# A change to a kernel

A Trainium2 kernel in raw Bass. Each change is traced through the code before it is run; then its result is given, and at the end why.

## The inputs

From the reference program:

~~~python
D_MODEL = 1024
BATCH = 1
SEQ = 256
DEPTH = 2
CTX_LEN = 256
GRID_W = 64
MLA_HEADS = 8
MLA_NOPE = 64
MLA_ROPE = 32
MLA_V = 64
MLA_QK = MLA_NOPE + MLA_ROPE
Q_LORA = 768
KV_LORA = 256
NA_HEADS = 8
NA_DIM = 64
NA_KH = 8
NA_KW = 16
D_FF = 4 * D_MODEL
N_BRANCH = 2
ROPE_BASE = 10000.0
ROPE_PAIRS = MLA_ROPE // 4
EPS = 1e-6
Q_BLOCK = 128
OFF_CQ = N_BRANCH * D_MODEL
OFF_CKV = OFF_CQ + Q_LORA
OFF_KR = OFF_CKV + KV_LORA
OFF_NA = OFF_KR + MLA_ROPE
IN_COLS = OFF_NA + 3 * NA_HEADS * NA_DIM
N_MEM = 256
GROUP_WIDTH = 512
D_MIX = 4 * GROUP_WIDTH
NORM_EPS = 1e-6
RET_HEADS = 4
RET_HEAD_DIM = 128
RET_CHUNK = 128
SSD_HEADS = 8
SSD_HEAD_DIM = 64
SSD_GROUPS = 2
SSD_STATE = 128
SSD_CONV = 4
SSD_CHUNK = 128
SSD_BC = SSD_GROUPS * SSD_STATE
SSD_CONV_DIM = GROUP_WIDTH + 2 * SSD_BC
SSD_NORM_GROUP = GROUP_WIDTH // SSD_GROUPS
DT_MIN = 1e-3
DT_MAX = 1e-1
A_INIT_MIN = 1.0
A_INIT_MAX = 16.0
SB_HEADS = 4
SB_HEAD_DIM = 128
SB_BLOCK = 128
MEM_HEADS = 4
MEM_HEAD_DIM = 128
def setup_inputs(seed=0):
    out = dict(first_inputs(seed))
    for name, value in second_inputs(seed + 1).items():
        if name != "x":
            out[name + "_2"] = value
    return out
def setup_inputs(seed=0):
    import zlib
    import numpy as np
    out = dict(_drawn_inputs(seed))
    spreads = {}
    factors = {'g_qa': 8.0,
     'g_mla_q': 8.0,
     'g_mla_k': 8.0,
     'g_na_q': 8.0,
     'g_na_k': 8.0,
     'rpb': 8.0,
     'pre_norm_g_2': 2.781,
     'post_norm_g_2': 4.782,
     'conv_b_2': 4.294,
     'd_skip_2': 200.0,
     'ssd_norm_g_2': 18.338,
     'mem_norm_g_2': 8.0}
    for name, (base, spread) in spreads.items():
        noise = np.random.default_rng([zlib.crc32(name.encode()), seed]).standard_normal(out[name].shape)
        drawn = base * np.exp(spread * noise) if base else spread * noise
        out[name] = jnp.asarray(drawn.astype(out[name].dtype))
    for name, factor in factors.items():
        out[name] = (out[name] * factor).astype(out[name].dtype)
    return out
~~~

## The kernel

This version passes the check below. Parts that the changes do not touch are left out, as marked.

~~~python
from contextlib import ExitStack
import numpy as np
import concourse.bass as bass
from concourse import mybir
F32 = mybir.dt.float32
ALU = mybir.AluOpType
ACT = mybir.ActivationFunctionType
AXX = mybir.AxisListType.X
P = 128
D, L, T, TC = 1024, 2, 256, 256
KT = D // P
TT = T + TC
QL, KVL, NH, NOPE, ROPE, VD = 768, 256, 8, 64, 32, 64
# ... lines 14 to 16 left out
EPS = 1e-6
# ... lines 18 to 20 left out
GRID, KW, KH = 64, 16, 8
NEG = -1e30
AHEAD = 3
VALUES_AT = (1, 4, 5)
QUAD = (0, 2, 1, 3)
LINE = 128
HALF = 8
TURN_BANKS, VALUE_BANKS, GATE_BANKS = (0, 1, 2, 3, 4), (5,), (6, 7)
LATE_BANKS = (0, 1, 2, 3, 4, 5)
QUERY_BANKS, LATENT_BANKS, QUERY_TILES = (1, 4), (2,), (None, (0,), (3,), (5,), (6,), (7,))
FILL_FROM, FILL_STEPS = (34, 18), (4, 2)
GATES = [4, 5, 6, 7, 0, 1, 2, 3] + list(range(8, 16))
ADA = 24
FIRST = 8
# ... lines 35 to 38 left out
GROUP = 3
# ... lines 40 to 44 left out
SMALL, SMALL_RAW, SMALL_HI = 1024, 6, 4
# ... lines 46 to 53 left out
def weight_entries():
    out = []
    late = [2 * FIRST]
    def add(key, src, l, k0, nk, cols):
        out.append((key, src, l, k0, nk, cols))
        if l == 0 and src != "w_ada":
            for _ in range(AFTER.get((key[0], *key[2:]), 0)):
                j = late[0]
                late[0] += 1
                add(("row", 0, j), "w_ada", 0, 0, KT, range(P * j, P * j + P))
    def halves(key, src, l, nk, cols):
        for a in range(2):
            add((*key, a), src, l, P * (nk // 2) * a, nk // 2, cols)
# ... lines 67 to 118 left out
    for l in range(L):
# ... lines 120 to 123 left out
        for n, i in enumerate(GATES):
            c0 = (O_RG, O_Z, O_SG, O_MG)[i // 4] + P * (i % 4)
            add(("gate", l, i), "w_in_2", l, 0, KT, range(c0, c0 + P))
            if n == 7:
                memory("memk", l, 3)
            if n == 13 and l == 0:
# ... lines 130 to 137 stand in the diff
            for i in range(3):
                memory("memk", l + 1, i)
            memory("memv", l + 1, 0)
    return out
def kind(key):
    return 1 if key[0] in SPLIT else 2 if key[0] in PLAIN2 else 3 if key[0] in SPLIT2 else None
def head_tile(gname, u):
    return (2 * (u // 4) + u % 2, u // 2 % 2) if gname[0] == "n" else divmod(u, 2)
def weight_chunks():
    chunks, place = [], {}
    for e in weight_entries():
        size = e[4] * len(e[5])
        if (not chunks or chunks[-1][1] + size > (SMALL if kind(e[0]) > 1 else SLOT)
# ... lines 151 to 156 left out
def ring_slots(chunks):
    out, small, held, big, pairs = [], {}, [], {}, {}
    for i, (entries, _) in enumerate(chunks):
# ... lines 160 to 165 left out
        elif new:
            small = {a: (-1, None if not i else big[a // 2][0]) for a in range(SMALL_RAW)}
            held = [pairs[0][0] if i else None] * SMALL_HI
            hi = -1
# ... lines 170 to 178 left out
        if kd == 3:
            hi = (hi + 1) % SMALL_HI
# ... lines 181 to 185 left out
def columns(sizes):
    at, out = 0, {}
# ... lines 188 to 191 left out
PARAMS, NPARAMS = columns([
# ... lines 193 to 199 left out
def program(nc, dram, numbers):
    chunks, place = weight_chunks()
    ctx = ExitStack()
    with ctx:
# ... lines 204 to 211 left out
        def signal(name, *key, by=1):
            s = sem(name)
            count[name] += by
            assert (name, *key) not in seen, (name, *key)
            seen[(name, *key)] = count[name]
            return s, by
        def event(name, *key):
            assert not numbers or (name, *key) in numbers, (name, *key)
            return sem(name), numbers.get((name, *key), 1)
        def buffers(ring_name, items):
            rings[ring_name], freed[ring_name] = items, [None] * len(items)
        def take(eng, ring_name, key, until, among=None):
            places = among or range(len(rings[ring_name]))
            s = places[turn.get((ring_name, among), 0) % len(places)]
            turn[ring_name, among] = turn.get((ring_name, among), 0) + 1
            if freed[ring_name][s] is not None:
                eng.wait_ge(*event(*freed[ring_name][s]))
            freed[ring_name][s] = until
            seen[("slot", ring_name, key)] = s
            return rings[ring_name][s]
# ... lines 232 to 235 left out
        def bank(key):
            return given("bank", key)
        buffers("bank", [ctx.enter_context(nc.psum_tensor(f"bank{i}", [P, 512], F32)) for i in range(BANKS)])
# ... lines 239 to 243 left out
        wide = sb("wide", [P, 16384 + 2 * HALF])
# ... lines 245 to 247 left out
        sq_all = sb("sq", [P, 4, TT])
# ... lines 249 to 255 left out
        par = sb("par", [P, NPARAMS])
# ... lines 257 to 272 left out
        probT = sb("probT", [P, 2, 4, T])
        stat = sb("stat", [P, 4, 4])
# ... lines 275 to 296 left out
        y2_hi = part("y2_hi", [P, 16, T], yT_at + 4 * HALF)
        probT_pair = [probT, nc.alloc_sbuf_tensor_at("probT1", [P, 2, 4, T], F32, offset=rs_at)]
        y2_lo = [part("y2_lo0", [P, KT, TT], x_at), part("y2_lo1", [P, KT, T], wide_at + 4 * (2048 + 2 * HALF))]
# ... lines 300 to 329 left out
        ident, ones, pair, eps, one = c("ident"), c("ones"), c("pair"), c("eps"), c("one")
        cq = lowrank[:, 0:3072].rearrange("p (k t) -> p k t", k=6)
        ckv = lowrank[:, 3072:4096].rearrange("p (k t) -> p k t", k=2)
        bias = lowrank[:, :].rearrange("p (q h k) -> p q h k", q=2, h=NH)
# ... lines 334 to 342 left out
        ada = wide[:, 0:16384].rearrange("p (j k c) -> p j k c", j=FIRST, k=KT)
        c_diag = lowrank[:, 0:2 * D]
        c_flat = c_rows[:, :, :].rearrange("p s k -> p (s k)")
        mv = wide[:, 12288:14336].rearrange("p (t e) -> p t e", t=4)
        nv = wide[:, 14336:16384].rearrange("p (t e) -> p t e", t=4)
        heads1 = {"mq": mq, "mk": mk, "nq": nq, "nk": nk, "cq": cq, "ckv": ckv}
        x2 = x[:, :, TC:TT]
        h2 = h[:, :, 0:T]
        mem = c_rows[:, :, :].rearrange("p s (k t) -> p (s k) t", t=T)
        memn = {"memn": x[:, :, 0:T], "memn_h": h[:, :, T:TT]}
        at = 2048 + 2 * HALF
        conv_in = wide[:, at:at + 8 * T].rearrange("p (i t) -> p i t", i=8)
        at += 8 * T
# ... lines 356 to 361 stand in the diff
        for name in ("rv", "sv", "memv", "xs"):
            vals2[name] = wide[:, at:at + 1024].rearrange("p (t e) -> p t e", t=2)
            at += 1024
        assert at <= 16384 + 2 * HALF
        gate = yT_all[:, HALF:HALF + KT * TT].rearrange("p (k t) -> p k t", t=T)
        yo = probT[:, :, :, :].rearrange("p a k t -> p (a k) t")
        du = prob_all[:, :, :].rearrange("p a t -> p (a t)")[:, 0:2 * W2].rearrange("p (a w) -> p a w", a=2)
        cbm = prob_all[:, :, :].rearrange("p a t -> p (a t)")[:, 2 * W2:4 * W2].rearrange("p (a w) -> p a w", a=2)
        rope_tmp = probT[:, 0, 0:2, :]
        work_all = probT[:, :, :, :].rearrange("p a k t -> p (a k t)")[:, 512:512 + 4 * W2]
        raw_all = probT[:, :, :, :].rearrange("p a k t -> p (a k t)")
        buffers("raw", [raw_all[:, TT * i:TT * i + TT] for i in range(4)])
        buffers("work", [work_all[:, W2 * i:W2 * i + W2] for i in range(4)])
        buffers("sb_abs", [cbm[:, i, :] for i in range(2)])
# ... lines 376 to 381 stand in the diff
            return y2_lo[0][:, k, 0:T] if k < 8 else y2_lo[1][:, k - 8, :]
        def c2(name):
            return con2[:, CONST2[name][0]:CONST2[name][1]]
# ... lines 385 to 423 left out
        def _(pe):
            used = {"chunk": -1, "open": set()}
            def next_bank(*key, until, among=None):
                return take(pe, "bank", key, until, among)
# ... lines 428 to 435 left out
            def split_weights(key):
                i, off, nk, w = place[key]
                piece = (i, half_of(key)) if slots[i][0] == 1 else (i,)
                if piece != used["chunk"]:
                    used["chunk"] = piece
                    pe.wait_ge(*event("w_lo", *piece))
                used["open"].add(piece)
                if slots[i][0] == 3:
                    both = small_hi[:, slots[i][3], :], small_lo[:, slots[i][1], :]
                else:
                    both = [w_parts[slots[i][3]][:, a, :] for a in range(2)]
                return [v[:, off:off + nk * w].rearrange("p (k w) -> p k w", k=nk) for v in both]
# ... lines 448 to 459 left out
            def full(ins, *key, more=False):
                ins.then_inc(*signal("psum_full", *key))
                for piece in used["open"]:
                    seen[("chunk_used", *piece)] = ("psum_full", *key)
                if not more:
                    used["open"] = set()
            def half_full(ins, *key):
                i = place[key][0]
                ins.then_inc(*signal("half_used", *key))
                seen[("chunk_used", i)] = ("half_used", *key)
                used["open"].discard((i,))
# ... lines 471 to 494 left out
            def half_tile(done, n, a, hi, lo, *key):
                ps = next_bank(*key, n, a, until=(done, *key[1:], n, a))
                full(split_linear(ps[:, 0:T], (*key, n), hi[:, :, cut[a]], lo[:, :, cut[a]], None), *key, n, a,
                     more=(a, n) != (1, KT - 1))
# ... lines 499 to 516 left out
            def nv_tile(l, i, t):
                ps = next_bank("nv", l, i, t, until=("v_copied", "nv", l, i, t))
                for a in range(2):
                    w = split_weights(("nv", l, i, a))
                    for k in range(4):
                        hi, lo = (v[:, 4 * a + k, P * t:P * t + P] for v in (h_hi1, h_lo1))
# ... lines 523 to 526 left out
            def split_values(name, l, lw, i):
                banks = [next_bank(name, l, i, t, until=("v_copied", name, l, i, t)) for t in range(2)]
                for a in range(2):
                    w = split_weights((name, lw, i, a))
                    for t in range(2):
                        for k in range(4):
                            hi, lo = (v[:, 4 * a + k, P * t:P * t + P] for v in (h2_hi, h2_lo))
# ... lines 534 to 598 left out
            def turn_modulation(l, j):
                ps = next_bank("adaT", l, j, until=("mod", l, j))
                row = given("tmp", ("ada", l, j))
# ... lines 602 to 628 left out
            for l in range(L):
# ... lines 630 to 634 left out
                banks = [next_bank("cq", l, i, until=(copied_by("cq", l), "cq", l, i)) for i in range(GROUP)]
# ... lines 636 to 706 left out
                for i in range(6):
                    g, part_of = divmod(i, 3)
                    by = ("q_added", l, 2 * g + 1) if part_of == 0 else ("roped", "mq", l, 4 * g + 2 * part_of - 1)
# ... lines 710 to 756 left out
                def gate_step(i):
# ... lines 758 to 763 left out
                    at = KT // FILL_STEPS[l]
# ... lines 765 to 775 left out
                banks = [next_bank("out", l, n, until=("x_attn", l, n)) for n in range(2)]
# ... lines 777 to 790 left out
                for g in range(NG):
                    if g == 0:
                        banks = [next_bank("ff1", l, n, until=("relu", l, n)) for n in range(2)]
# ... lines 794 to 837 left out
            for lw in range(L):
# ... lines 839 to 847 left out
                banks = [next_bank(name, l, i, until=(freed_by[name], name, l, i)) for name, i in PROJ2[0:2]]
# ... lines 849 to 924 left out
                def sb_tail(v):
                    pe.wait_ge(*event("sb_softplus", l, v))
                    ps = next_bank("sbT", l, v, until=("sb_tail", l, v), among=LATE_BANKS)
                    s = given("sq", ("sb", l, v))
# ... lines 929 to 931 left out
                def sb_value(hd):
# ... lines 933 to 935 left out
                    ps = next_bank("sbY", l, hd, until=("gated", l, 8 + hd), among=LATE_BANKS)
                    mm = causal_product(ps, vals2["sv"][:, :, P * hd:P * hd + P], given("work", ("sb_logit", l, hd)))
                    full(mm, "sbY", l, hd)
                def ret_mean(hd):
# ... lines 940 to 945 stand in the diff
                    ret_mean(hd)
                gate_tile(12)
                sb_tail(0)
                sb_tail(1)
# ... lines 950 to 955 stand in the diff
                if lw == 0:
                    memory_values(l, 0, 0, LATE_BANKS)
                sb_tail(2)
# ... lines 959 to 965 stand in the diff
                    hd, qt = divmod(u, 2)
                    pe.wait_ge(*event("copied2", "mq", l, hd))
                    pe.wait_ge(*event("copied2", "memk", l, hd))
                    return pe.matmul(ps[:, 0:T], heads2["mq"][:, hd, P * qt:P * qt + P], heads2["memk"][:, hd, :],
                                     start=True, stop=True)
                def mem_value(ps, hd):
                    for k in range(2):
                        pe.wait_ge(*event("v_copied", "memv", l, hd // 2, k))
                        mm = pe.matmul(ps[:, 0:T], vals2["memv"][:, k, P * hd:P * hd + P], probT[:, hd % 2, k, :],
                                       start=k == 0, stop=k == 1)
                    return mm
                def mem_gate(u):
                    if u in (1, 3):
                        gate_tile(14 + u // 2)
                    if u in (4, 7):
                        memory_values(l, 1, u // 7, LATE_BANKS)
                def output_half(ps, n, a):
                    w = split_weights(("out2", lw, n, a))
                    for k in range(8):
                        if n == 0:
                            pe.wait_ge(*event("y2_lo", l, 8 * a + k))
                        hi, lo = y2_hi[:, 8 * a + k, :], y2_rest(8 * a + k)
                        pe.matmul(ps[:, 0:T], w[0][:, k, :], hi, start=8 * a + k == 0, stop=False)
                        pe.matmul(ps[:, 0:T], w[0][:, k, :], lo, start=False, stop=False)
                        mm = pe.matmul(ps[:, 0:T], w[1][:, k, :], hi, start=False, stop=8 * a + k == 15)
                    if a == 0:
# ... lines 992 to 1000 stand in the diff
                        output_half(ps, n, 0)
                    output_half(ps, n, 1)
# ... lines 1003 to 1012 left out
        def _(sp):
            sp.dma_start(par[:, :], dram["par"]).then_inc(*signal("par_in", by=16))
            sp.dma_start(con[:, :], dram["con"]).then_inc(*signal("con_in", by=16))
            def first_chunk(j, after=None):
                if after is not None:
                    sp.wait_ge(*event(f"{'ada' if after in COLUMN_CHUNKS else 'rows'}_in{after}", after))
                name = f"ada_in{j}" if j in COLUMN_CHUNKS else f"rows_in{j}"
                sp.dma_start(ada[:, j, :, :], dram["ada"][j]).then_inc(*signal(name, j, by=16))
            def first_x(a, after):
                sp.wait_ge(*event(f"{'ada' if after in COLUMN_CHUNKS else 'rows'}_in{after}", after))
                half = slice(KT // 2 * a, KT // 2 * a + KT // 2)
                sp.dma_start(x[:, half, :], dram["x"][:, half, :]).then_inc(*signal(f"x_in{a}", by=16))
            at = [0]
            def weight_chunk(i):
                size = chunks[i][1]
                kd, slot, old, _, _ = slots[i]
                for j in old:
                    if slots[j][0] == 1:
                        sp.wait_ge(*event("w_lo", j, 1))
                    else:
                        sp.wait_ge(*event(*chunk_used(j)))
                to = small if kd > 1 else ring
                sp.dma_start(to[:, slot, 0:size], dram["w"][at[0]:at[0] + P * size].rearrange("(p s) -> p s", p=P)).then_inc(*signal(loaded(i), i, by=16))
                at[0] += P * size
# ... lines 1037 to 1044 left out
            for i in range(GROUP):
                weight_chunk(i)
            first_chunk(1, 3)
# ... lines 1048 to 1056 stand in the diff
                pool.wait_ge(*event("psum_full", "mv", l, 0, 3))
                pool.dma_start(bias[:, :, :, :], dram["bias"][l]).then_inc(*signal("bias_in", l, by=16))
                for b in range(ROWS, 48 if l == 0 else 0):
# ... lines 1060 to 1063 left out
                    pool.dma_start(prob_all[:, 2 * (b % 2):2 * (b % 2) + 2, :].rearrange("p a t -> p (a t)"),
                                   dram["rows0"][b - ROWS]).then_inc(*signal(f"rows0_in{b % 2}", b, by=16))
                for j in range(ADA if l == 0 else 0):
# ... lines 1067 to 1069 left out
                        pool.wait_ge(*event("row_used", 1, 2 * j - 3))
                    pool.dma_start(rows1[:, j % 2, :], dram["rows"][j]).then_inc(*signal(f"rows1_in{j % 2}", j, by=16))
            pool.wait_ge(*event("row_used", 1, 47))
# ... lines 1073 to 1078 stand in the diff
                r = take(act, "rs", (name, l), used)[0:rows, 0:w]
                act.wait_ge(*event("psum_full", "ss", name, l))
                act.activation(r, bank(("ss", name, l))[0:rows, 0:w], ACT.Ln, bias=eps[0:rows, :], scale=1.0 / n).then_inc(*signal("rs_log", name, l))
                act.wait_ge(*event("rs_log", name, l))
                act.activation(r, r, ACT.Exp, scale=-0.5).then_inc(*signal("rs", name, l))
            def square(name, l, k, n, src, rows=slice(0, P), kr=False):
# ... lines 1085 to 1087 left out
                s = take(act, "sq", (name, l, k), until)
# ... lines 1089 to 1091 left out
                act.activation(s[rows, 0:src.shape[-1]], src, ACT.Square).then_inc(*signal("squared", name, l, k))
            def half_square(name, l, k, a, done):
                s = take(act, "sq", (name, l, k), ("psum_full", "ss", name, l, 1)) if a == 0 else given("sq", (name, l, k))
                act.wait_ge(*event(*done, k, a))
                act.activation(s[:, cut[a]], x[:, k, cut[a]], ACT.Square).then_inc(*signal("squared", name, l, k, a))
            def half_rms(name, l, a, used):
                r = (take(act, "rs", (name, l), used) if a == 0 else given("rs", (name, l)))[:, cut[a]]
                act.wait_ge(*event("psum_full", "ss", name, l, a))
                act.activation(r, bank(("ss", name, l, a))[:, 0:T], ACT.Ln, bias=eps, scale=1.0 / D).then_inc(*signal("rs_log", name, l, a))
                act.wait_ge(*event("rs_log", name, l, a))
                act.activation(r, r, ACT.Exp, scale=-0.5).then_inc(*signal("rs", name, l, a))
# ... lines 1103 to 1112 left out
            def copy_values(name, l, i, t, dst, src_key):
                act.wait_ge(*event("psum_full", *src_key))
                act.activation(dst, bank(src_key)[:, 0:dst.shape[-1]], ACT.Copy).then_inc(*signal("v_copied", name, l, i, t))
            def modulation(l, j):
                row = take(act, "tmp", ("ada", l, j), ("psum_full", "adaT", l, j))
                act.wait_ge(*event("psum_full", "ada", l, j))
                act.activation(row[0:2, 0:256], bank(("ada", l, j))[0:2, 0:256], ACT.Copy).then_inc(*signal("ada_copied", l, j))
            def first_square(k):
                until = ("square_summed", "n1", 0, k) if k < 4 else ("square_used", "n1", 0, max(k, 5) - 1) if k < 6 else ("psum_full", "ss", "n1", 0)
                s = take(act, "sq", ("n1", 0, k), until)
                act.activation(s, x[:, k, :], ACT.Square).then_inc(*signal("squared", "n1", 0, k))
            def softmax(tiles, per, between=None, spare=None):
                for i in range(len(tiles) + AHEAD):
                    if i >= AHEAD:
# ... lines 1127 to 1135 left out
                        act.activation(probT_pair[(i - AHEAD) // 4 % 2 if per == 4 else 0][:, hd % 2, 0:w // P, P * qt:P * qt + P],
                                           bank((g, "T", v))[:, 0:w].rearrange("p (k q) -> p k q", q=P), ACT.Copy).then_inc(*signal("probT", g, v))
                    if i < len(tiles):
# ... lines 1139 to 1141 left out
                        act.activation(e[:, 0:w], bank((g, "S", u))[:, 0:w], ACT.Exp, bias=stat[:, u % 4, 0:1],
                                           accum_out=stat[:, u % 4, 1:2]).then_inc(*signal("exp", g, u))
# ... lines 1144 to 1163 left out
            def split_weights(key, ahead=2, later=0):
                pieces, end = splits_until(split_next["at"], key, ahead, later)
                for i, a in pieces:
                    if slots[i][0] == 1:
                        split_half(i, a)
                        continue
                    _, slot, _, pair, before = slots[i]
                    size = chunks[i][1]
                    act.wait_ge(*event(loaded(i), i))
                    for j in before:
                        for used in [chunk_used(j)] if slots[j][0] == 3 else [chunk_used(j, 0), chunk_used(j, 1)]:
                            act.wait_ge(*event(*used))
                    act.activation(small_hi[:, pair, 0:size], small[:, slot, 0:size], ACT.Copy).then_inc(*signal("w_hi", i))
                split_next["at"] = max(split_next["at"], end)
# ... lines 1178 to 1181 left out
            for l in range(L):
# ... lines 1183 to 1185 left out
                def high_n2(k, a):
# ... lines 1187 to 1189 left out
                    act.activation(h_hi2[l][:, k, cut[a]], given("raw", ("n2", l, k, a))[:, cut[a]], ACT.Identity,
                                   bias=mod(l, a)[:, 24 + k:25 + k]).then_inc(*signal("h_hi", "n2", l, k, a))
                def norm2():
                    rms("n2", l, D, P, cw, ("scaled", "n2", l, KT - 1))
                    for k in range(KT):
# ... lines 1195 to 1198 left out
                        for s in ((1, 0) if t0 == 0 else (0,)):
                            cols = slice((1 - s) * TC, (1 - s) * TC + TC)
                            ins = act.activation(h_hi2[l][:, k, cols], r[:, cols], ACT.Identity,
                                                 bias=mod(l, s)[:, 24 + k:25 + k])
# ... lines 1203 to 1225 left out
                def high_h(j):
                    k, _, both = streams(l)[j]
                    if l and j < KT:
                        act.wait_ge(*event("scaled", "n1", l, j))
                        act.activation(h_hi1[:, k, cut[0]], given("raw", ("n1", l, k))[:, cut[0]], ACT.Identity,
                                       bias=mod(l, 0)[:, k:k + 1]).then_inc(*signal("h_hi", "n1", l, j))
# ... lines 1232 to 1334 left out
                def split_gate(g, u):
# ... lines 1336 to 1341 left out
                    n, at = divmod(tile_index(l, g, u) - FILL_FROM[l], FILL_STEPS[l])
# ... lines 1343 to 1423 left out
            for lw in range(L):
# ... lines 1425 to 1431 left out
                for name, *i in PROJ2:
# ... lines 1433 to 1448 left out
                    elif name in ("sq", "sk", "mq"):
                        act.wait_ge(*event("psum_full", name, l, i))
                        act.activation(heads2[name][:, i, :], bank((name, l, i))[:, 0:T], ACT.Copy,
                                           scale=float(P) ** -0.5 if name == "mq" else 1.0).then_inc(*signal("copied2", name, l, i))
# ... lines 1453 to 1465 left out
                def gate_exp(n):
# ... lines 1467 to 1469 left out
                    act.activation(e[:, 0:T], bank(("gate", l, i))[:, 0:T], ACT.Exp, scale=-1.0).then_inc(*signal("gate_exp2", l, i))
# ... lines 1471 to 1476 left out
                for hd in range(8):
# ... lines 1478 to 1480 left out
                    act.activation(e[:, 0:W2], bank(("seg", l, hd))[:, 0:W2], ACT.Exp).then_inc(*signal("seg_exp", l, hd))
# ... lines 1482 to 1497 left out
                def sb_softplus(hd):
# ... lines 1499 to 1501 left out
                    act.activation(s2[:, 0:W2], s2[:, 0:W2], ACT.Exp).then_inc(*signal("sb_exp", l, hd))
                    act.wait_ge(*event("sb_exp", l, hd))
                    act.activation(s[:, 0:W2], s2[:, 0:W2], ACT.Ln, bias=one).then_inc(*signal("sb_log", l, hd))
                def sb_weight(hd):
                    z = given("work", ("sb_logit", l, hd))[:, 0:W2]
                    act.wait_ge(*event("sb_tail", l, hd))
                    act.activation(z, z, ACT.Exp).then_inc(*signal("sb_w", l, hd))
# ... lines 1509 to 1523 left out
                sb_softplus(2)
                sb_weight(1)
# ... lines 1526 to 1531 stand in the diff
                    memory_values(l, 0, 0)
                sb_weight(2)
                gate_logistic(13)
# ... lines 1535 to 1540 stand in the diff
                def with_memory(g, u):
                    if u in (2, 3):
                        split_weights(("out2", lw, 0, u % 2), 1)
# ... lines 1544 to 1546 left out
                        (gate_exp, gate_logistic)[u % 2](13 + u // 2)
                    if u in (4, 7):
                        memory_values(l, 1, u // 7)
# ... lines 1550 to 1555 stand in the diff
                    square("n4", l, k, KT, yo[:, k, :])
                if lw + 1 < L:
                    memory_keys(l + 1, 0)
                rms("n4", l, D, P, T, ("x_out", l, KT - 1))
# ... lines 1560 to 1566 left out
        def _(dve):
# ... lines 1568 to 1572 left out
            def copy(name, l, i, dst, rows=slice(0, P)):
                dve.wait_ge(*event("psum_full", name, l, i))
                dve.tensor_copy(dst, bank((name, l, i))[rows, 0:dst.shape[-1]]).then_inc(*signal("copied", name, l, i))
# ... lines 1576 to 1583 left out
            def scale_norm(name, l, k, dst, gain, rows, w, slot, last=True):
                dve.wait_ge(*event("rs", *slot))
                dve.scalar_tensor_tensor(dst, dst, gain, given("rs", slot)[rows, 0:w], ALU.mult, ALU.mult).then_inc(*signal("normed", name, l, k))
# ... lines 1587 to 1589 left out
            def softmax(tiles, per, y_out, between=None, beyond=None):
                for i in range(len(tiles) + AHEAD + 3):
                    if i < len(tiles):
# ... lines 1593 to 1600 left out
                        dve.tensor_reduce(stat[:, u % 4, 0:1], s[:, 0:w], AXX, ALU.max, negate=True).then_inc(*signal("neg_max", g, u))
                    if 1 <= i <= len(tiles):
# ... lines 1603 to 1606 left out
                        dve.tensor_scalar(e, e, stat[:, v % 4, 2:3], None, ALU.mult).then_inc(*signal("probs", g, v))
# ... lines 1608 to 1626 left out
            def split_weights(key, ahead=2, later=0):
                pieces, end = splits_until(split_next["at"], key, ahead, later)
                for i, a in pieces:
                    if slots[i][0] == 1:
                        split_half(i, a)
                        continue
                    _, slot, _, pair, _ = slots[i]
                    size = chunks[i][1]
                    dve.wait_ge(*event("w_hi", i))
                    dve.tensor_tensor(small_lo[:, slot, 0:size], small[:, slot, 0:size],
                                      small_hi[:, pair, 0:size].bitcast(F32), ALU.subtract).then_inc(*signal("w_lo", i))
                split_next["at"] = max(split_next["at"], end)
# ... lines 1639 to 1664 left out
            def row_products(l, b, w):
# ... lines 1666 to 1668 left out
                for s in range(2):
                    ins = dve.scalar_tensor_tensor((product1 if l else product if b < 40 else product2)[:, s, :], w, 1.0, c_rows[:, s, :], ALU.mult, ALU.mult,
                                                   accum_out=mod_sum[:, l, s, b:b + 1])
                ins.then_inc(*signal("row_used", l, b))
            def row_modulation(b, n):
                cols = slice(b, b + n)
                dve.wait_ge(*event("row_used", 0, b + n - 1))
                for s in (1, 0):
                    ins = dve.tensor_tensor(mod(0, s)[:, cols], mod_sum[:, 0, s, cols], p("b_ada", 0)[:, cols], ALU.add)
# ... lines 1678 to 1700 left out
            def modulation(l, j):
                a = bank(("adaT", l, j))[:, 0:4].rearrange("p (n s) -> p n s", s=2)
                dve.wait_ge(*event("psum_full", "adaT", l, j))
                for s in (1, 0):
                    ins = dve.tensor_tensor(mod(l, s)[:, 2 * j:2 * j + 2], a[:, :, s], p("b_ada", l)[:, 2 * j:2 * j + 2],
# ... lines 1706 to 1708 left out
                dve.tensor_scalar(memn[where][:, k, :], mem[:, k, :], p("mem", l - L)[:, k:k + 1], None,
                                  ALU.mult).then_inc(*signal(where, l, k))
            for l in range(L):
                t0 = q0(l)
                cw = TT - t0
                def scale_h(j):
# ... lines 1715 to 1720 left out
                    for s in both:
                        cols = slice((1 - s) * TC, (1 - s) * TC + TC)
                        ins = dve.scalar_tensor_tensor(h[:, k, cols], x[:, k, cols], amp[:, 0, k, s:s + 1],
                                                       given("rs", ("n1", l))[:, cols], ALU.mult, ALU.mult)
                    ins.then_inc(*signal("scaled", "n1", l, j))
                def low_h(j):
# ... lines 1727 to 1735 left out
                    for s in both:
                        cols = slice((1 - s) * TC, (1 - s) * TC + TC)
                        ins = dve.scalar_tensor_tensor(h_lo1[:, k, cols], h[:, k, cols], mod(l, s)[:, k:k + 1],
# ... lines 1739 to 1788 left out
                def gains(which, g, l):
                    for s in range(2):
                        at = 8 + 24 * which
# ... lines 1792 to 1919 left out
                    dve.tensor_tensor(v, v, given("sq", ("rope", i, l))[:, 0:cw], ALU.add).then_inc(*signal("q_added", l, i))
                def scale_query(h):
                    i, g = h // 2, h // 4
                    r = slice(NOPE * (h % 2), NOPE * (h % 2) + NOPE)
                    at = ROPE * QUAD.index(h % 4)
# ... lines 1925 to 1983 left out
                for k in range(KT):
                    dve.wait_ge(*event("b_hi", "y", l, k))
                    ins = dve.tensor_tensor(b_parts[:, 1, k, t0:TT], y_heads(k)[:, t0:TT],
# ... lines 1987 to 2017 left out
                def residual(n, base, done, *key):
                    dve.wait_ge(*event("psum_full", *key))
                    for s in ((1, 0) if t0 == 0 else (0,)):
                        cols = slice((1 - s) * TC, (1 - s) * TC + TC)
                        ins = dve.scalar_tensor_tensor(
# ... lines 2023 to 2055 left out
                for k in range(KT + 1 if l else 0):
                    if k < KT:
                        r = take(dve, "raw", ("n2", l, k), ("h_lo", "n2", l, k))
                        for s in ((1, 0) if t0 == 0 else (0,)):
                            cols = slice((1 - s) * TC, (1 - s) * TC + TC)
                            ins = dve.scalar_tensor_tensor(
# ... lines 2062 to 2064 left out
                    if k:
# ... lines 2066 to 2068 left out
                        for s in ((1, 0) if t0 == 0 else (0,)):
                            cols = slice((1 - s) * TC, (1 - s) * TC + TC)
                            ins = dve.scalar_tensor_tensor(h_parts[:, 1, v, cols], r[:, cols], mod(l, s)[:, 24 + v:25 + v],
# ... lines 2072 to 2125 left out
            for lw in range(L):
# ... lines 2127 to 2135 left out
                for name, *i in PROJ2:
                    i = i[0] if i else 0
                    split_weights((name, lw, i, 1) if name in ("rv", "sv") else ("dt", lw) if name == "dt" else (name, lw, i), 3)
                    if name == "xbc":
# ... lines 2140 to 2145 left out
                        for j in range(1, 4):
                            ins = dve.scalar_tensor_tensor(xbc[:, i, j:T], conv_in[:, i, 0:T - j], taps[:, 3 - j:4 - j],
# ... lines 2148 to 2203 left out
                    dve.tensor_tensor(y2_rest(k), y2(k), y2_hi[:, k, :].bitcast(F32), ALU.subtract).then_inc(*signal("y2_lo", l, k))
# ... lines 2205 to 2248 left out
                    dve.tensor_scalar(z, bank(("sbS", l, hd))[:, 0:W2], float(P) ** -0.5, None,
                                      ALU.mult).then_inc(*signal("sb_logit", l, hd))
# ... lines 2251 to 2314 left out
                def with_memory(g, u):
                    if u in (2, 3):
                        split_weights(("out2", lw, 0, u % 2), 1)
                    if u > 3:
                        low_y(4 + u)
                    if 2 <= u < 6:
                        (gate_silu, gate_product)[u % 2](13 + u // 2)
# ... lines 2322 to 2327 stand in the diff
                        dve.wait_ge(*event("psum_full", "memv", l, 1, 1))
                        for k in range(KT):
                            memory_gain(l + 1, k)
                    dve.wait_ge(*event("psum_full", "out2", l, n))
                    dve.tensor_copy(yo[:, n, :], bank(("out2", l, n))[:, 0:T]).then_inc(*signal("out_copied", l, n))
# ... lines 2333 to 2335 left out
                for k in range(KT):
                    then(dve.scalar_tensor_tensor(yo[:, k, :], yo[:, k, :], p("post", lw)[:, k:k + 1],
                                                  given("rs", ("n4", l))[:, 0:T], ALU.mult, ALU.mult))
                    dve.tensor_tensor(x2[:, k, :], x2[:, k, :], yo[:, k, :], ALU.add).then_inc(*signal("x_out", l, k))
# ... lines 2340 to 2342 left out
def lay_out(a):
# ... lines 2344 to 2350 left out
    def feature_major(v):
        return np.ascontiguousarray(v.T.reshape(KT, P, -1).transpose(1, 0, 2))
# ... lines 2353 to 2373 left out
    par = np.zeros((P, NPARAMS), np.float32)
# ... lines 2375 to 2383 left out
    rows = T // GRID
    q, k = np.arange(T)[:, None], np.arange(T)[None, :]
    qr, qc, kr, kc = q // GRID, q % GRID, k // GRID, k % GRID
    kh = min(KH, rows)
    r_start = np.clip(qr - kh // 2, 0, rows - kh)
# ... lines 2389 to 2392 left out
    bias = np.where(inside, a["rpb"][:, :, dr, dc], np.float32(NEG))
    bias = np.ascontiguousarray(bias.reshape(L, NH, 2, P, T).transpose(0, 3, 2, 1, 4)).astype(np.float32)
    rows = np.ascontiguousarray(np.stack([
        block(("row",), "w_ada", 1, 0, KT, range(256 * j, 256 * j + 256)) for j in range(ADA)]))
    ada = np.ascontiguousarray(np.stack([
        block(("column",) if j in COLUMN_CHUNKS else ("row",), "w_ada", 0, 0, KT, range(256 * j, 256 * j + 256)).reshape(P, KT, 256)
# ... lines 2399 to 2405 stand in the diff
    con = np.zeros((P, NCONST), np.float32)
    put = lambda arr, table, name, v, r=slice(0, P): arr.__setitem__((r, slice(*table[name])), v)
    put(con, CONST, "ident", np.eye(P))
# ... lines 2409 to 2421 left out
    row = (t // GRID).astype(np.float32)[None, :] * inv[:, None]
# ... lines 2423 to 2442 left out
def kernel(**inputs):
    import concourse.bacc as bacc
    from concourse.bass_utils import run_bass_kernel_spmd
    arrays = lay_out({k: np.asarray(v) for k, v in inputs.items()})
# ... lines 2447 to 2457 stand in the diff
~~~

## The check

Each version is built for the chip and then run in the instruction-level simulator with its race detector on. The run must end, and the outputs must be finite and agree with the reference within bounds. A version can fail by a data race, a semaphore race, a deadlock, NaN or inf, wrong values, a read of memory that it has not written, or a refusal by the build. The simulator fills memory that was never written with NaN and refuses most reads of bytes that still belong to an earlier tile.

## Change 1, to the kernel above

~~~diff
--- before.py
+++ after.py
@@ -130,8 +130,13 @@
                 memory("memv", l, 0)
             if n == 15:
                 memory("memv", l, 1)
-        for n in range(KT):
-            halves(("out2", l, n), "w_out_2", l, 16, range(P * n, P * n + P))
+        if l + 1 < L:
+            for n in range(KT):
+                halves(("out2", l, n), "w_out_2", l, 16, range(P * n, P * n + P))
+        else:
+            for c in range(2):
+                for a in range(8):
+                    add(("out2", l, c, a), "w_out_2", l, 2 * P * a, 2, range(512 * c, 512 * c + 512))
         if l + 1 < L:
             for t in PROJ2[0:2]:
                 projection(l + 1, *t)
@@ -356,6 +361,7 @@
         xbc = wide[:, at:at + 2048].rearrange("p (i t) -> p i t", i=8)
         at += 2048
         heads2, vals2 = {}, {}
+        turned_at = at
         for name in ("rq", "rk", "sq", "sk", "mq", "memk"):
             heads2[name] = wide[:, at:at + 1024].rearrange("p (h t) -> p h t", h=4)
             at += 1024
@@ -376,6 +382,9 @@
         con2 = lowrank[:, 0:NCONST2]
         dt_row = cq_last[:, 0:T]
         delta = lowrank[:, NCONST2:NCONST2 + 96].rearrange("p (a w) -> p a w", a=6)
+        x_turned = wide[:, turned_at:turned_at + 2 * D].rearrange("p (t f) -> p t f", t=2)
+        post_row = heads2["sq"].rearrange("p h t -> p (h t)")
+        final = probT[:, :, :, :].rearrange("p a k t -> p (a k t)").rearrange("p (t f) -> p t f", t=2)
         def y2(k):
             return x[:, k, 0:T] if k < 8 else conv_in[:, k - 8, :]
         def y2_rest(k):
@@ -940,6 +949,14 @@
                     pe.wait_ge(*event("ret_y", l, hd))
                     ps = next_bank("retM", l, hd, until=("ret_centre", l, hd), among=LATE_BANKS)
                     full(pe.matmul(ps[:, 0:T], ones, y2(hd), start=True, stop=True), "retM", l, hd)
+                def turn_x(j):
+                    c, t = divmod(j, 2)
+                    if lw + 1 < L:
+                        return
+                    ps = next_bank("x_turn", j, until=("x_turned", j), among=LATE_BANKS)
+                    for i in range(4):
+                        mm = pe.transpose(ps[:, P * i:P * i + P], x2[:, 4 * c + i, P * t:P * t + P], ident)
+                    full(mm, "x_turn", j)
                 sb_scores(0)
                 sb_scores(1)
                 for hd in range(4):
@@ -950,6 +967,7 @@
                 sb_scores(2)
                 for hd in range(4):
                     sum_squares(("ret", hd), l, 1, T, among=LATE_BANKS)
+                turn_x(0)
                 sb_scores(3)
                 gate_tile(13)
                 sb_value(0)
@@ -959,7 +977,10 @@
                 sb_value(1)
                 if lw == 0:
                     memory_values(l, 0, 1, LATE_BANKS)
+                turn_x(1)
+                turn_x(2)
                 sb_tail(3)
+                turn_x(3)
                 sb_value(2)
                 sb_value(3)
                 def mem_score(ps, u):
@@ -992,9 +1013,36 @@
                         half_full(mm, "out2", lw, n, 0)
                     else:
                         full(mm, "out2", l, n)
+                def output_rows(banks, c, a):
+                    w = split_weights(("out2", lw, c, a))
+                    for t in range(2):
+                        for i in range(2):
+                            k = 2 * a + i
+                            if c == 0 and t == 0:
+                                pe.wait_ge(*event("y2_lo", l, k))
+                            hi, lo = (v[:, P * t:P * t + P] for v in (y2_hi[:, k, :], y2_rest(k)))
+                            pe.matmul(banks[t][:, :], hi, w[0][:, i, :], start=k == 0, stop=False)
+                            pe.matmul(banks[t][:, :], hi, w[1][:, i, :], start=False, stop=False)
+                            mm = pe.matmul(banks[t][:, :], lo, w[0][:, i, :], start=False, stop=k == 15)
+                        if a == 7:
+                            full(mm, "out2", l, c, t, more=t == 0)
+                    if a < 7:
+                        half_full(mm, "out2", lw, c, a)
+                def row_banks(c):
+                    return [next_bank("out2", l, c, t, until=("row_scaled", c, t), among=QUERY_BANKS if c else GATE_BANKS)
+                            for t in range(2)]
                 def first_half():
-                    output_half(next_bank("out2", l, 0, until=("out_copied", l, 0), among=GATE_BANKS), 0, 0)
+                    if lw + 1 < L:
+                        output_half(next_bank("out2", l, 0, until=("out_copied", l, 0), among=GATE_BANKS), 0, 0)
+                    else:
+                        output_rows(row_banks(0), 0, 0)
                 softmax_attention([(("memory", l), u, 2, mem_score, mem_value) for u in range(8)], 2, mem_gate, first_half)
+                if lw + 1 == L:
+                    for j in range(1, 16):
+                        if j in (1, 8):
+                            banks = row_banks(1) if j == 8 else [bank(("out2", l, 0, t)) for t in range(2)]
+                        output_rows(banks, j // 8, j % 8)
+                    break
                 for n in range(KT):
                     ps = bank(("out2", l, 0)) if n == 0 else next_bank("out2", l, n, until=("out_copied", l, n))
                     if n:
@@ -1048,9 +1096,12 @@
             first_chunk(2, 0)
             for i in range(GROUP, len(chunks)):
                 weight_chunk(i)
-            sp.wait_ge(*event("x_out", 2 * L - 1, KT - 1))
-            sp.dma_start(dram["out"], x2).then_inc(*signal("result_stored", by=16))
-            sp.wait_ge(*event("result_stored"))
+            for t in range(2):
+                for a in range(2):
+                    sp.wait_ge(*event("row_out", a, t))
+                    sp.dma_start(dram["out"][t][:, 512 * a:512 * a + 512],
+                                 final[:, t, 512 * a:512 * a + 512]).then_inc(*signal("result_stored", t, a, by=16))
+            sp.wait_ge(*event("result_stored", 1, 1))
         @block.gpsimd
         def _(pool):
             for l in range(L):
@@ -1073,6 +1124,8 @@
             pool.dma_start(mem, dram["mem"]).then_inc(*signal("mem_in", by=16))
             pool.wait_ge(*event("psum_full", "out", L - 1, KT - 1))
             pool.dma_start(con2, dram["con2"]).then_inc(*signal("con2_in", by=16))
+            pool.wait_ge(*event("psum_full", "sbS", 2 * L - 1, 3))
+            pool.dma_start(post_row, dram["post"]).then_inc(*signal("post_in", by=16))
         @block.scalar
         def _(act):
             def rms(name, l, n, rows, w, used):
@@ -1526,6 +1579,13 @@
                 gate_split(13)
                 gate_exp(13)
                 sb_softplus(3)
+                def turn_x(j):
+                    c, t = divmod(j, 2)
+                    if lw + 1 == L:
+                        act.wait_ge(*event("psum_full", "x_turn", j))
+                        act.activation(x_turned[:, t, 512 * c:512 * c + 512], bank(("x_turn", j))[:, :],
+                                       ACT.Copy).then_inc(*signal("x_turned", j))
+                turn_x(0)
                 high_y(0)
                 high_y(1)
                 if lw == 0:
@@ -1535,6 +1595,8 @@
                 sb_weight(3)
                 if lw == 0:
                     memory_values(l, 0, 1)
+                for j in range(1, 4):
+                    turn_x(j)
                 high_y(2)
                 high_y(3)
                 gate_split(14)
@@ -1550,6 +1612,26 @@
                 softmax([(("memory", l), u, T) for u in range(8)], 2, with_memory)
                 for k in range(12, 16):
                     high_y(k)
+                def row_square(c, t):
+                    s = take(act, "sq", ("row", c, t), ("row_squared", c, t))
+                    act.wait_ge(*event("psum_full", "out2", l, c, t))
+                    act.activation(s, bank(("out2", l, c, t))[:, :], ACT.Square,
+                                   accum_out=stat[:, 2 * c + t, 3:4]).then_inc(*signal("row_squared", c, t))
+                if lw + 1 == L:
+                    for j in range(16):
+                        split_weights(("out2", lw, j // 8, j % 8), 3)
+                        if j == 9:
+                            row_square(0, 0)
+                            row_square(0, 1)
+                    for t in range(2):
+                        row_square(1, t)
+                        act.wait_ge(*event("row_squared", 1, t))
+                        act.wait_ge(*event("row_mean", t))
+                        act.activation(delta[:, 1, t:t + 1], stat[:, 2 + t, 3:4], ACT.Ln, bias=delta[:, 0, t:t + 1],
+                                       scale=1.0 / D).then_inc(*signal("row_log", t))
+                        act.wait_ge(*event("row_log", t))
+                        act.activation(delta[:, 2, t:t + 1], delta[:, 1, t:t + 1], ACT.Exp, scale=-0.5).then_inc(*signal("row_rs", t))
+                    break
                 for k in range(KT):
                     split_weights(("out2", lw, k, 1), 3)
                     act.wait_ge(*event("out_copied", l, k))
@@ -2322,6 +2404,30 @@
                 softmax([(("memory", l), u, T) for u in range(8)], 2, y_out, with_memory)
                 for k in range(12, 16):
                     low_y(k)
+                def row_scale(c, t):
+                    dve.wait_ge(*event("psum_full", "out2", l, c, t))
+                    dve.tensor_tensor(final[:, t, 512 * c:512 * c + 512], bank(("out2", l, c, t))[:, :],
+                                      post_row[:, 512 * c:512 * c + 512], ALU.mult).then_inc(*signal("row_scaled", c, t))
+                if lw + 1 == L:
+                    for j in range(16):
+                        split_weights(("out2", lw, j // 8, j % 8), 3)
+                        if j == 9:
+                            dve.wait_ge(*event("post_in"))
+                            row_scale(0, 0)
+                            row_scale(0, 1)
+                            for t in range(2):
+                                dve.wait_ge(*event("row_squared", 0, t))
+                                dve.tensor_scalar(delta[:, 0, t:t + 1], stat[:, t, 3:4], 1.0 / D, EPS,
+                                                  ALU.mult, ALU.add).then_inc(*signal("row_mean", t))
+                    for t in range(2):
+                        row_scale(1, t)
+                        dve.wait_ge(*event("row_rs", t))
+                        for a in range(2):
+                            row = final[:, t, 512 * a:512 * a + 512]
+                            dve.wait_ge(*event("row_scaled", a, t))
+                            dve.scalar_tensor_tensor(row, row, delta[:, 2, t:t + 1], x_turned[:, t, 512 * a:512 * a + 512],
+                                                     ALU.mult, ALU.add).then_inc(*signal("row_out", a, t))
+                    break
                 for n in range(KT):
                     split_weights(("out2", lw, n, 1), 3)
                     if lw + 1 < L and n == 0:
@@ -2399,7 +2505,8 @@
         for j in range(FIRST)]))
     rows0 = np.ascontiguousarray(np.stack([
         block(("row",), "w_ada", 0, 0, KT, range(P * b, P * b + P)) for b in range(ROWS, 48)]))
-    return {"w": w, "par": par, "rows": rows, "rows0": rows0, "ada": ada, "bias": bias, "mem": feature_major(a["mem_2"][0]),
+    post = np.ascontiguousarray(np.broadcast_to(a["post_norm_g_2"][L - 1][None, :], (P, D)))
+    return {"w": w, "post": post, "par": par, "rows": rows, "rows0": rows0, "ada": ada, "bias": bias, "mem": feature_major(a["mem_2"][0]),
             "x": feature_major(np.concatenate([a["ctx"][0], a["x"][0]])), **fixed}
 def constants():
     i = np.arange(P)
@@ -2447,11 +2554,11 @@
     def build(numbers):
         nc = bacc.Bacc("TRN2", target_bir_lowering=False, num_devices=1, dynamic_dma_scratch_size=1024)
         dram = {n: nc.dram_tensor(f"in_{n}", v.shape, F32, kind="ExternalInput").ap() for n, v in arrays.items()}
-        dram["out"] = nc.dram_tensor("out_0", (P, KT, T), F32, kind="ExternalOutput").ap()
+        dram["out"] = nc.dram_tensor("out_0", (T // P, P, D), F32, kind="ExternalOutput").ap()
         return nc, program(nc, dram, numbers)
     _, numbers = build({})
     nc, again = build(numbers)
     assert again == numbers
     r = run_bass_kernel_spmd(nc, [{f"in_{n}": v for n, v in arrays.items()}], core_ids=[0])
     out = r.results[0]["out_0"]
-    return np.ascontiguousarray(out.transpose(2, 1, 0).reshape(1, T, D))
+    return np.ascontiguousarray(out.reshape(1, T, D))
~~~

### Trace

1. The hunks in order:
- Weight list: for the last layer, `out2` becomes 16 chunks, key `(c, a)`, each with 2 K-tiles by 512 columns.
- Views: `x_turned` lies over `rq` and `rk`, `post_row` over `sq`, `final` over `probT`.
- PE: `turn_x(j)` adds transposes into `LATE_BANKS`. `output_rows` accumulates into two full banks, from `GATE_BANKS` for c=0 and `QUERY_BANKS` for c=1.
- SP: four output stores on `result_stored`.
- Pool: loads `post_row` after `sbS` 3.
- ACT: `turn_x`, `row_square`, and Ln/Exp on `delta`.
- DVE: `row_scale`, `row_mean`, `row_out`.
- Host: `post`, the output shape and the final reshape.

2. Do the chunks keep size and order? Each holds 2*512 = 1024 values, equal to `SMALL` and to the former 8*128. For a=0 the rows start at 0, for a=3 at 768, for a=7 at 1792. `output_rows` uses k = 2a+i: 0,1, then 6,7, then 14,15. The weight rows and `y2` tiles match.

3. Does accumulation start and stop once per bank? For each t, the first matmul has k=0 and `start=True`. For k=1 and later `start` is false. The only stop is the `lo` matmul at k=15. The output is [128,512] fp32, or 2048 bytes, exactly one bank. The three products are hi·w_hi, hi·w_lo and lo·w_hi, as before. t=0 and t=1 use different banks, so neither start clears the other's bits.

4. Are weight slots released correctly? For a<7, `half_full` records the chunk's last matmul. For a=7, t=0 passes `more=True`, then t=1 records the later increment and clears `open`. With four high slots and a lead of three, splitting chunk 12 at j=10 needs chunk 8 used. PE reaches chunk 8 with banks 1 and 4 and needs no `row_squared`. No cycle arises here.

5. Are the `x_turned` bytes free? `turned_at` is where `rq` starts, and 2*D = 2048 values cover `rq` and `rk`. PE issues the transposes after the retention work. The Trainium skill's TensorE page says MATMULs complete in program order, so once `x_turn` is full, earlier PE reads are over. Transpose i of group c puts tile 4c+i at columns 128i, which gives features 512c+128i. The source `x2` is `x[:, :, TC:TT]`, apart from the `x[:, k, 0:T]` half used by `y2`.

6. Can the extra banks deadlock? Printed takes from the six late banks, starting at turn 0, run x0, S3, Y0, T2, Y1, x1, x2, T3, x3, Y2, Y3. If all rotate there, x2 needs `x_turned` 0, T3 needs S3's release, and x3 needs `gated` 8. ACT drains x3 before `high_y(2)`. If DVE ran `low_y(2)` before `gated` 8, this would lock, but that DVE order is left out. The printed lines do not establish a cycle.

7. Is `post_row` safe? Pool waits for `psum_full` of `sbS` 3, PE's last printed reader of `sq`, and loads 1024 values per partition. DVE waits `post_in` before the first `row_scale`. That wait closes the question.

8. Is `final` written while `probT` is still being read? `row_scale(0,t)` waits for `out2` 0,t, which is after j=7 on PE and after every `mem_value`. The memory values have been turned into `y2` by then, because `y2_lo` 14 and 15 were awaited. The four blocks of 512 fill 2048 values, the size of `probT`.

9. Are the statistics right? `row_square` writes stat rows 0..3, column 3. `row_mean` forms sum0/D + EPS, and Ln computes sum1/D plus that. Exp with -0.5 gives the inverse root. The waits `row_squared`, `row_mean`, `row_log` and `row_rs` order these. ACT's queue is FIFO, so `row_rs` also comes after the `x_turned` copies. The final sum is product times rs plus `x_turned`.

10. Who reads each `out2` bank? ACT: `act.wait_ge(*event("psum_full", "out2", l, c, t))`, then Square over `bank(("out2", l, c, t))[:, :]`. DVE: `dve.wait_ge(*event("psum_full", "out2", l, c, t))`, then `tensor_tensor` over the same bank. The question is whether anything separates these two reads.

11. For c=0, both engines reach j=9 after splitting through the same lead. ACT runs `row_square(0,0)`; DVE waits for `post_in`, loaded long before, and runs `row_scale(0,0)`. Both cover 128 partitions and 512 columns of one gate bank. `row_squared` is awaited by DVE only after both scales. ACT never waits `row_scaled`. For c=1, t=0, both again start from `psum_full` of `out2` 1,0, and DVE waits `row_rs` only after its scale. All four pairs are unordered.

12. Does read against read matter? The Trainium skill's PSUM page says any two different engines on one bank and quadrant at the same time raise `PSUM_COLLISION`, ScalarE read with VectorE read included, and colliding readers mostly get wrong data. The removed path for this layer had DVE copy the bank to `yo`, and ACT squared `yo` after `out_copied`, so only one engine read the bank. The new path drops that separation.

13. Are the stores sound? SP waits `row_out` for (0,0), (1,0), (0,1), (1,1) as (a,t), the order DVE signals. The stores add to 64 and SP waits only for 64, so partial completions cannot satisfy it. The output [2,128,1024] reshapes to tokens by features.

14. Layout, accumulation, weight recycling and stores hold. The bank order at x3 rests on a hidden line. The strongest finding is the unordered ACT and DVE reading of all four `out2` banks, for which no wait exists. Some doubt remains over whether the detector counts two reads as a bank conflict. The forecast is a PSUM bank conflict.

Verdict before the run: it fails with a data race (chance of passing: 45 in 100).

### Result

The version failed with a data race.

~~~text
PsumBankConflict: PSUM bank conflict (core 0): DVE READ(bank7) and the earlier Activation READ(bank7) both use PSUM bank 7, partitions 0-31, and nothing orders them: the earlier instruction is Activation instruction #1567 and engine DVE is only synchronized with Activation instructions through #1566.
Prior Instruction I-17692 : ACT Activation wait:S[psum_full]>=849 out=[dt.float32@sq_set:[[2048, 128], [1, 512]], dt.float32@stat_set+3:[[16, 128], [1, 1]]] in=[dt.float32@bank7_set:[[512, 128], [1, 512]], 0, 1, 0] func=ActivationFunctionType.Square  update:S[row_squared]++1
Current Instruction I-22313 : DVE TensorTensor wait:S[psum_full]>=849 out=[dt.float32@probT_set:[[2048, 128], [1, 512]]] in=[dt.float32@bank7_set:[[512, 128], [1, 512]], dt.float32@wide_set+8208:[[16400, 128], [1, 512]]] op=AluOpType.mult  update:S[row_scaled]++1
~~~

## Trying a fix

Steps 10 to 12 found it: Activation #1567 and DVE I-22313 read bank7, both released by `psum_full` 849, with DVE synchronized only through #1566. In `row_scale`, one wait for `row_squared` of the same (c, t) must order all four pairs; the reverse wait would delay the statistics.

~~~diff
--- before.py
+++ after.py
@@ -2407,4 +2407,5 @@
                 def row_scale(c, t):
                     dve.wait_ge(*event("psum_full", "out2", l, c, t))
+                    dve.wait_ge(*event("row_squared", c, t))
                     dve.tensor_tensor(final[:, t, 512 * c:512 * c + 512], bank(("out2", l, c, t))[:, :],
                                       post_row[:, 512 * c:512 * c + 512], ALU.mult).then_inc(*signal("row_scaled", c, t))
~~~

Each DVE read now follows the ACT read of its bank, for both values of c. A new wait could close a cycle, but `row_square` waits on no `row_scaled`; before `row_square(1, 1)` ACT needs only `row_mean`, signalled from c=0. DVE already awaited these squares through `row_mean` and `row_rs`. The remaining risk is a hidden fault in the last sums, the stores or the c=1 reads, which the stopped run had not reached. Chance of passing: 89 in 100.

The patched version passed the check.

The run confirms the added wait in the simulator; the patched version was not run on a chip. The patch cures the fault, giving up the overlap of the two reads of one bank. A `row_scaled` wait in `row_square` would be another place. The forecast's "ACT needs only `row_mean`" is false: ACT also waits `psum_full`, `row_squared` and `row_log`. Before `row_mean`, DVE waits `row_squared` itself.

## Why change 1 failed

The rule that decides is on the Trainium skill's PSUM page: accesses of two engines to one bank and quadrant must be ordered, reads against reads included. Before the change, DVE alone copied each bank to `yo`, and ACT squared `yo` after `out_copied`.

A chip would be exposed too: that page reports `PSUM_COLLISION` and mostly wrong data for simultaneous ScalarE and VectorE reads. This kernel on a chip is not run.

The trace in hindsight. The forecast before the first run was right, and steps 10 to 12 decided it. Steps 4, 5, 6 and 7 rested partly on left-out lines: likely `splits_until`, other readers of `rq` and `rk`, the DVE order around `gated` 8, and the body of `sb_scores`. Step 14's doubt whether the detector counts two reads as a conflict is settled: it does. Step 6's possible cycle at `x_turn` 3 is answered for the simulator, since the patched version keeps that bank order and ends. The message names only the first pair; that the other three would also be flagged is likely, not run.

To carry over. When a change makes two engines access one PSUM bank in the same quadrant, reads included, check that waits, direct or through another engine, order one access after the other has completed; a shared wait on the matmul orders neither read against the other.
